# A change to a kernel

A Trainium2 kernel in raw Bass. Each change is traced through the code before it is run; then its result is given, and at the end why.

## The inputs

From the reference program:

~~~python
D_MODEL = 1024
BATCH = 1
SEQ = 256
DEPTH = 4
CHUNK = 64
N_MIXERS = 3
HEAD_DIM = 64
N_HEADS = D_MODEL // HEAD_DIM
FOX_BLOCK = 128
B_LEFT_CHUNKS = 8
REL_CLIP = 128
C_KV_HEADS = N_HEADS // 8
C_GROUP = N_HEADS // C_KV_HEADS
C_WINDOW = 128
C_LEFT_CHUNKS = C_WINDOW // CHUNK - 1
ROPE_THETA = 10000.0
D_FF = 2816
CONV_WIDTH = 3
PLE_DIM = 256
EPS = 1e-6
FORGET_BIAS = 4.0
N_A = (DEPTH + 2) // 3
N_B = (DEPTH + 1) // 3
N_C = DEPTH // 3
kernel_name = "hybrid_streaming_fox_relpos_swa_convffn"
_drawn_inputs = setup_inputs
def setup_inputs(seed: int = 0) -> dict:
    key = jax.random.key(seed)
    ks = jax.random.split(key, 24)
    f32 = jnp.float32
    D = D_MODEL
    nrm = lambda k, shape, s: jax.random.normal(k, shape, f32) * s
    gain = lambda k, shape: 1.0 + 0.05 * jax.random.normal(k, shape, f32)
    c_cols = D + 2 * C_KV_HEADS * HEAD_DIM
    return {
        "x": nrm(ks[0], (BATCH, SEQ, D), 1.0),
        "p": nrm(ks[1], (DEPTH, BATCH, SEQ, PLE_DIM), 1.0),
        "attn_norm": gain(ks[2], (DEPTH, D)),
        "w_in_a": nrm(ks[3], (N_A, D, 3 * D + N_HEADS), D ** -0.5),
        "b_f": FORGET_BIAS + 0.5 * jax.random.normal(ks[4], (N_A, N_HEADS), f32),
        "qn_a": gain(ks[5], (N_A, HEAD_DIM)),
        "kn_a": gain(ks[6], (N_A, HEAD_DIM)),
        "w_in_b": nrm(ks[7], (N_B, D, 3 * D), D ** -0.5),
        "rel_bias": nrm(ks[8], (N_B, 2 * REL_CLIP + 1, N_HEADS), 0.5),
        "qn_b": gain(ks[9], (N_B, HEAD_DIM)),
        "kn_b": gain(ks[10], (N_B, HEAD_DIM)),
        "w_in_c": nrm(ks[11], (N_C, D, c_cols), D ** -0.5),
        "sinks": nrm(ks[12], (N_C, N_HEADS), 0.5),
        "qn_c": gain(ks[13], (N_C, HEAD_DIM)),
        "kn_c": gain(ks[14], (N_C, HEAD_DIM)),
        "w_o": nrm(ks[15], (DEPTH, D, D), D ** -0.5),
        "ffn_norm": gain(ks[16], (DEPTH, D)),
        "w_up": nrm(ks[17], (DEPTH, D, 2 * D_FF), D ** -0.5),
        "conv_w": nrm(ks[18], (DEPTH, CONV_WIDTH, 2 * D_FF), CONV_WIDTH ** -0.5),
        "conv_b": nrm(ks[19], (DEPTH, 2 * D_FF), 0.01),
        "w_down": nrm(ks[20], (DEPTH, D_FF, D), D_FF ** -0.5),
        "ple_norm": gain(ks[21], (DEPTH, D)),
        "w_ple_gate": nrm(ks[22], (DEPTH, D, D), D ** -0.5),
        "w_ple_proj": nrm(ks[23], (DEPTH, PLE_DIM, D), PLE_DIM ** -0.5),
    }
def setup_inputs(seed=0):
    import zlib
    import numpy as np
    out = dict(_drawn_inputs(seed))
    spreads = {}
    factors = {'qn_a': 3.612,
     'kn_a': 4.14,
     'qn_b': 8.0,
     'kn_b': 8.0,
     'sinks': 8.0,
     'qn_c': 8.0,
     'kn_c': 8.0,
     'conv_b': 4.768,
     'ple_norm': 3.917}
    for name, (base, spread) in spreads.items():
        noise = np.random.default_rng([zlib.crc32(name.encode()), seed]).standard_normal(out[name].shape)
        drawn = base * np.exp(spread * noise) if base else spread * noise
        out[name] = __import__('jax').numpy.asarray(drawn.astype(out[name].dtype))
    for name, factor in factors.items():
        out[name] = (out[name] * factor).astype(out[name].dtype)
    return out
~~~

## The kernel

This version passes the check below. Parts that the changes do not touch are left out, as marked.

~~~python
from contextlib import ExitStack
import concourse.bass as bass
from concourse import mybir
import numpy as np
F32 = mybir.dt.float32
F32R = mybir.dt.float32r
ALU = mybir.AluOpType
ACT = mybir.ActivationFunctionType
AX = mybir.AxisListType
P = 128
D = 1024
SEQ = 256
DEPTH = 4
TT = SEQ // P
KC = D // P
HEADS = 16
HD = 64
# ... lines 18 to 21 left out
CHUNK = 64
BIG = 1.0e30
FOX, REL, SWA = 0, 1, 2
MIXER = [i % 3 for i in range(DEPTH)]
UNIT = 2048
HALF = UNIT // 2
# ... lines 28 to 30 left out
ROW_UNITS = 4
DOWN_UNITS = FC // 2
DOWN_TAIL = 3
FIRST_IN, FIRST_O, FIRST_PLE, FIRST_UP, FIRST_DOWN, FIRST_GATE = [], [], [], [], [], []
# ... lines 35 to 44 left out
BLOCKS = {
    FOX: [("q", 0, 2), ("q", 1, 2), ("k", 0, 2), ("k", 1, 2), ("v", 0, 2), ("v", 1, 2)],
    REL: [("q", 0, 2), ("q", 1, 2), ("k", 0, 2), ("k", 1, 2), ("v", 0, 2), ("v", 1, 2)],
    SWA: [("kv", 0, 1), ("q", 0, 2), ("q", 1, 2)],
}
SEQUENCE = {m: [(0, 0), (1, 0), (0, 1), (1, 1)] + [(i, t) for i in range(2, len(b)) for t in range(TT)]
            for m, b in BLOCKS.items()}
FIRST_BLOCK = [sum(len(BLOCKS[m]) for m in MIXER[:i]) for i in range(DEPTH)]
ITEMS = {m: [s for s in SEQUENCE[m] if b[s[0]][0] != "v"] for m, b in BLOCKS.items()}
VS = {m: [s for s in SEQUENCE[m] if "v" in b[s[0]][0]] for m, b in BLOCKS.items()}
FIRST_ITEM = [sum(len(ITEMS[m]) for m in MIXER[:i]) for i in range(DEPTH)]
FIRST_V = [sum(len(VS[m]) for m in MIXER[:i]) for i in range(DEPTH)]
# ... lines 57 to 64 stand in the diff
    def __init__(self, engine, sem):
        self.engine, self.sem, self.n = engine, sem, 0
    def inc(self, ins):
        ins.then_inc(self.sem, 1)
        self.n += 1
    def wait(self):
        self.engine.wait_ge(self.sem, self.n)
# ... lines 72 to 86 left out
def trunk(nc, weights, x_in, p_in, gains, smalls, bf_in, conv, wf_in, rel_in, ident_in, consts_in, out):
    with ExitStack() as ctx:
        sb = lambda name, shape, dt=F32, c=ctx: c.enter_context(nc.sbuf_tensor(name, shape, dt))
        sem = lambda name: ctx.enter_context(nc.semaphore(name))
# ... lines 91 to 94 left out
        tok = sb("tok", [P, TT, D])
        hT_hi = sb("hT_hi", [P, KC, SEQ], F32R)
        hT_lo = sb("hT_lo", [P, KC, SEQ], F32R)
        gain = sb("gain", [P, 2, D])
        ident = sb("ident", [P, P])
# ... lines 100 to 114 left out
        den = sb("den", [P, 2, HEADS])
# ... lines 116 to 129 left out
        kT_hi = sb("kT_hi", [P, HEADS // 2, SEQ], F32R)
        kT_lo = sb("kT_lo", [P, HEADS // 2, SEQ], F32R)
        v_hi = sb("v_hi", [P, TT, D], F32R)
        v_lo = sb("v_lo", [P, TT, D], F32R)
        pT_hi = sb("pT_hi", [P, 2, 2 * SEQ], F32R)
        pT_lo = sb("pT_lo", [P, 2, 2 * SEQ], F32R)
        with ExitStack() as only_fox:
            fz = sb("fz", [HEADS, SEQ], F32, only_fox)
            fe = sb("fe", [HEADS, SEQ], F32, only_fox)
            fmin = sb("fmin", [HEADS, SEQ], F32, only_fox)
        with ExitStack() as only_swa:
            rope_c = sb("rope_c", [P, 512], F32, only_swa)
            rope_s = sb("rope_s", [P, 512], F32, only_swa)
            kdup = sb("kdup", [P, 2, 256], F32, only_swa)
# ... lines 144 to 151 stand in the diff
        acc, aux = bank[:4], bank[4:]
        maskA = consts[:, C_MASKA:C_MASKA + 384]
        maskC = consts[:, C_MASKC:C_MASKC + 384]
        maskB = consts[:, C_MASKB:C_MASKB + CHUNK]
        sel_raw = consts[:, C_SEL:C_SEL + HEADS]
        cos = consts[:, C_COS:C_COS + 64].rearrange("p (t s) -> p t s", t=TT)
# ... lines 158 to 163 stand in the diff
        unit_used = sem("unit_used")
        ident_landed = sem("ident_landed")
        consts_landed = sem("consts_landed")
# ... lines 167 to 171 left out
        rel_landed = [sem("rel_landed0"), sem("rel_landed1")]
# ... lines 173 to 185 left out
        in_done = sem("in_done")
# ... lines 187 to 189 left out
        qn_raw = sem("qn_raw")
        qn_ready = sem("qn_ready")
        qk_tr = sem("qk_tr")
        qkT_hi_ready = sem("qkT_hi_ready")
# ... lines 194 to 200 stand in the diff
        f_ln = sem("f_ln")
        cum_sum = sem("cum_sum")
        cum_hi_ready = sem("cum_hi_ready")
# ... lines 204 to 209 left out
        pn_first = sem("pn_first")
        pn_second = sem("pn_second")
        pt_done = sem("pt_done")
        pt_hi_ready = sem("pt_hi_ready")
# ... lines 214 to 233 left out
        def wait_tile(engine, update, t):
            if t == 0:
                engine.wait_ge(tile_done, update + 1)
            else:
                engine.wait_ge(unit_used, LAST_UNIT[update] + 1)
        def wait_block(engine, L, i, t):
            if t == 0:
                engine.wait_ge(in_done, FIRST_BLOCK[L] + i + 1)
            else:
                engine.wait_ge(unit_used, FIRST_IN[L] + sum(b[2] for b in BLOCKS[MIXER[L]][:i + 1]))
# ... lines 244 to 249 left out
        def item_place(m, n):
            kind, c, _ = BLOCKS[m][ITEMS[m][n][0]]
# ... lines 252 to 254 left out
        def _(sp):
            for t in range(TT):
                sp.dma_start(x[:, t, :], x_in[t * P:(t + 1) * P, :]).then_inc(x_landed[t], 16)
                if t == 0:
                    sp.dma_start(ident[:], ident_in).then_inc(ident_landed, 16)
# ... lines 260 to 276 left out
        def _(act):
            own = Chain(act, act_own)
            def split_hi(u, slot, half, first=False, halves=(0, 1)):
                for q in halves:
# ... lines 281 to 284 left out
                    nc.scalar.activation(w_hi[:, slot, q * HALF:(q + 1) * HALF], w_raw[:, raw, :], ACT.Copy).then_inc(hi_ready, 1)
            def split_next(u):
                if u + RING < UNITS:
                    split_hi(u + RING, u % RING, half_of(u + RING))
# ... lines 289 to 300 left out
            def round_hT(n, t):
                for b in range(2):
                    act.wait_ge(tr_done, 4 * n + 2 * t + b + 1)
                    nc.scalar.activation(hT_hi[:, 4 * b:4 * b + 4, t * P:(t + 1) * P],
                                         acc[2 * t + b][:, :].rearrange("p (c s) -> p c s", c=4),
                                         ACT.Copy).then_inc(hT_hi_ready, 1)
# ... lines 307 to 311 left out
            def norm(n, units, before=None, between=None):
                units = list(units)
# ... lines 314 to 339 left out
            nc.scalar.activation(wf_hi[:], wf_raw[:], ACT.Copy).then_inc(wf_hi_ready, 1)
            nc.scalar.activation(nsink[:], sink, ACT.Copy, scale=-1.0).then_inc(sink_ready, 1)
            act.wait_ge(consts_landed, 16)
            nc.scalar.activation(sel[:], sel_raw, ACT.Copy).then_inc(sel_ready, 1)
            for L in range(DEPTH):
                m = MIXER[L]
# ... lines 346 to 364 stand in the diff
                        n = item0 + it
                        if n >= 2:
                            act.wait_ge(qn_raw, n - 1)
                        nc.scalar.activation(sq[:, n % 2, 0:item_cols(m, it)], src[:, 0:item_cols(m, it)],
                                             ACT.Square, scale=HD ** -0.5).then_inc(sq_ready, 1)
                    if kind == "v":
                        nc.scalar.activation(v_hi[:, t, c * 512:(c + 1) * 512], src[:, :], ACT.Copy).then_inc(v_hi_ready, 1)
                    if kind == "kv":
                        for twice in range(2):
                            ins = nc.scalar.activation(
# ... lines 375 to 387 stand in the diff
                        nc.scalar.activation(cum[0:HEADS, :], fz[:], ACT.Copy).then_inc(cum_hi_ready, 1)
                    if m == FOX and s == 4:
                        k = L // 3
                        act.wait_ge(f_z, k + 1)
                        own.inc(nc.scalar.activation(fe[:], fz[:], ACT.Abs))
                        own.wait()
# ... lines 394 to 401 stand in the diff
                        c0, c1 = (0, P) if qb == 0 else (P, 3 * P)
                        act.wait_ge(s_min, 2 * g + qb + 1)
                        nc.scalar.activation(sc[:, h % SC, c0:c1], sc[:, h % SC, c0:c1], ACT.Exp,
                                             bias=nmax[:, qb, h:h + 1], scale=-1.0,
                                             accum_out=den[:, qb, h:h + 1]).then_inc(p_ready, 1)
                    if m == SWA:
                        nc.scalar.activation(esink[:, :, h], nmax[:, :, h], ACT.Exp, bias=sink[:, h:h + 1]).then_inc(esink_ready, 1)
                def round_pT(h):
                    g = HEADS * L + h
# ... lines 411 to 430 stand in the diff
                    act.wait_ge(unit_used, FIRST_PLE[L] + 1)
                    for b in range(2):
                        nc.scalar.activation(pp[:, 0, b * 512:(b + 1) * 512], aux[b][:, :], ACT.Copy).then_inc(pp_first, 1)
                norm(3 * L + 1, group(L, "o"), between=copy_pp)
                split_next(FIRST_PLE[L])
                def up_unit(u, slot, half, k):
                    b = slot % 2
                    act.wait_ge(unit_used, u + 1)
# ... lines 439 to 449 left out
                    nc.scalar.activation(gT_hi[:, k, :], gate_c[:, b, :], ACT.Copy).then_inc(gT_hi_ready, 1)
# ... lines 451 to 461 left out
        def _(dve):
            own = Chain(dve, dve_own)
            def split_lo(u, slot, half, halves=(0, 1)):
                for q in halves:
                    dve.wait_ge(hi_ready, u * 2 + (q + 1))
                    cols = slice(q * HALF, (q + 1) * HALF)
                    nc.vector.tensor_tensor(w_lo[:, slot, cols], w_raw[:, half(q)[0], :], w_hi[:, slot, cols].bitcast(F32),
                                            ALU.subtract).then_inc(lo_ready, 1)
            def split_next(u):
                if u + RING < UNITS:
                    split_lo(u + RING, u % RING, half_of(u + RING))
# ... lines 473 to 498 left out
            def normalise(n, t):
# ... lines 500 to 504 left out
                nc.vector.scalar_tensor_tensor(tok[:, t, :], x[:, t, :], rstd[:, t:t + 1], gain[:, n % 2, :],
                                               ALU.mult, ALU.mult).then_inc(tok_ready, 1)
            def rest_hT(n, t):
                for b in range(2):
                    dve.wait_ge(hT_hi_ready, 4 * n + 2 * t + b + 1)
                    part = (slice(None), slice(4 * b, 4 * b + 4), slice(t * P, (t + 1) * P))
                    nc.vector.tensor_tensor(hT_lo[part], acc[2 * t + b][:, :].rearrange("p (c s) -> p c s", c=4),
                                            hT_hi[part].bitcast(F32), ALU.subtract).then_inc(hT_ready, 1)
            def norm(n, units, add, between=None):
                units = list(units)
# ... lines 515 to 541 left out
            for L in range(DEPTH):
                m = MIXER[L]
                item0, v0 = FIRST_ITEM[L], FIRST_V[L]
                dve.wait_ge(ps_hi, L + 1)
                nc.vector.tensor_tensor(p_lo[:], p_raw[:], p_hi[:].bitcast(F32), ALU.subtract).then_inc(ps_ready, 1)
                def sum_item(i):
                    n, cols = item0 + i, item_cols(m, i)
                    dve.wait_ge(sq_ready, n + 1)
                    nc.vector.reduce_sum(hsum[:, n % 2, 0:cols // HD],
                                         sq[:, n % 2, 0:cols].rearrange("p (h d) -> p h d", d=HD),
                                         axis=AX.X).then_inc(hsum_ready, 1)
                def scale_item(i):
                    n, cols = item0 + i, item_cols(m, i)
                    blk, t = ITEMS[m][i]
                    dve.wait_ge(hrstd_ready, n + 1)
                    if n >= 2:
                        dve.wait_ge(qk_tr, n - 1)
                    if BLOCKS[m][blk][0] == "kv":
# ... lines 560 to 580 stand in the diff
                        ins = nc.vector.tensor_tensor(v_lo[:, t, cols], src[:, :], v_hi[:, t, cols].bitcast(F32), ALU.subtract)
                    else:
                        for twice in range(2):
                            at = lambda a: a[:, t, 0:256].rearrange("p (h c d) -> p h c d", c=2, d=HD)[:, :, twice, :]
                            ins = nc.vector.tensor_tensor(at(v_lo), src[:, P:2 * P].rearrange("p (h d) -> p h d", d=HD),
                                                          at(v_hi).bitcast(F32), ALU.subtract)
# ... lines 587 to 594 stand in the diff
                    if is_item:
                        sum_item(s)
                    if released:
                        split_next(released.pop(0))
                    if is_item:
                        scale_item(s)
                    if (blk, t) in VS[m]:
# ... lines 602 to 609 stand in the diff
                        nc.vector.tensor_scalar(fz[:], aux[3][0:HEADS, 0:SEQ], bf[:, k:k + 1], None, ALU.add).then_inc(f_z, 1)
                    if m == FOX and s == 5:
                        own.inc(nc.vector.tensor_scalar(fmin[:], fz[:], 0.0, None, ALU.min))
                        own.wait()
                        dve.wait_ge(f_ln, k + 1)
                        nc.vector.tensor_tensor_scan(fz[:], fmin[:], fe[:], 0.0, ALU.add, ALU.subtract).then_inc(cum_sum, 1)
                    if m == FOX and s == 7:
# ... lines 617 to 637 stand in the diff
                            add = rel[:, (h // 4) % 2, h % 4, P * (1 - qb):SEQ]
                        else:
                            add = (maskA if m == FOX else maskC)[:, c0:c1]
                        start = nsink[:, h:h + 1] if m == SWA else 3.0e38
                        nc.vector.tensor_tensor_reduce(out=sc[:, h % SC, c0:c1], in0=aux[h % 2][:, qb * SEQ:qb * SEQ + c1 - c0],
                                                       in1=add, scale=1.0, scalar=start, op0=ALU.add, op1=ALU.min,
                                                       accum_out=nmax[:, qb, h:h + 1]).then_inc(s_min, 1)
                def invert_sums(h):
                    g = HEADS * L + h
                    dve.wait_ge(p_ready, 2 * g + 2)
                    if m == SWA:
                        dve.wait_ge(esink_ready, h + 1)
                        own.inc(nc.vector.tensor_tensor(den[:, :, h], den[:, :, h], esink[:, :, h], ALU.add))
# ... lines 651 to 673 stand in the diff
                    if 1 <= h < HEADS + 1:
                        invert_sums(h - 1)
                    if 2 <= h < HEADS + 2:
# ... lines 677 to 686 stand in the diff
                        nc.vector.tensor_copy(pp[:, 1, b * 512:(b + 1) * 512], aux[2 + b][:, :]).then_inc(pp_second, 1)
                norm(3 * L + 1, group(L, "o"), lambda t: add_tile(3 * L + 1, t), between=copy_pp)
                split_next(FIRST_PLE[L])
                def up_unit(u, slot, half, k):
# ... lines 691 to 693 left out
                    for tap in (1, 0):
                        lag = 2 - tap
                        for side, buf in ((0, gate_c), (1, up_c)):
                            if tap == 0:
                                dve.wait_ge(conv_tap, k * 2 + (2 * FC * L + side + 1))
                            ins = nc.vector.scalar_tensor_tensor(
                                buf[:, b, lag:SEQ], aux[slot][:, side * SEQ:side * SEQ + SEQ - lag],
                                c[:, 4 * side + tap:4 * side + tap + 1], buf[:, b, lag:SEQ], ALU.mult, ALU.add)
                            if tap == 1:
                                ins.then_inc(conv_tap, 1)
                    ins.then_inc(conv_done, 1)
# ... lines 705 to 714 left out
        def _(pool):
            own = Chain(pool, pool_own)
# ... lines 717 to 720 left out
            def load_bias(g4):
                pool.dma_start(rel[:, g4 % 2, :, :], rel_in[:, 4 * g4:4 * g4 + 4, :]).then_inc(rel_landed[g4 % 2], 16)
            def rsqrt(dst, src, width, done):
                own.inc(nc.gpsimd.tensor_scalar(src, src, EPS, None, ALU.add))
                own.wait()
                nc.gpsimd.tensor_tensor(dst, src, neghalf[:, 0:width], ALU.pow).then_inc(done, 1)
# ... lines 727 to 731 left out
            own.wait()
# ... lines 733 to 743 left out
            own.wait()
            for L in range(DEPTH):
                m = MIXER[L]
                item0 = FIRST_ITEM[L]
                if L:
                    pool.wait_ge(unit_used, FIRST_GATE[L - 1])
                    pool.dma_start(p_raw[:], p_in[L]).then_inc(p_landed, 16)
                    pool.wait_ge(unit_used, LAST_UNIT[3 * L - 1])
# ... lines 752 to 756 left out
                for part in (pT_hi, pT_lo):
                    ins = nc.gpsimd.memset(part[:, :, 0:P].bitcast(F32), 0.0)
                    ins.then_inc(zero_ready, 1)
                if m == SWA:
# ... lines 761 to 767 left out
                    own.wait()
                for i, (blk, t) in enumerate(ITEMS[m]):
                    n = item0 + i
                    kind = BLOCKS[m][blk][0]
# ... lines 772 to 776 left out
                    pool.wait_ge(qn_raw, n + 1)
                    if m != SWA:
                        nc.gpsimd.tensor_tensor(item, item, hgain[:, L, which, :].unsqueeze(1).to_broadcast([P, heads, HD]),
                                                ALU.mult).then_inc(qn_ready, 1)
# ... lines 781 to 784 left out
                    own.wait()
# ... lines 786 to 789 left out
                    else:
                        kd = kdup[:, t, :].rearrange("p (h c a d) -> p h c a d", c=2, a=2, d=HD // 2)
                        outs = [kd[:, :, c, :, :] for c in range(2)]
                    for o in outs:
                        own.inc(nc.gpsimd.tensor_tensor(o[:, :, 0, :], rc[:, :, 0, :], rs[:, :, 1, :], ALU.subtract))
                        last = nc.gpsimd.tensor_tensor(o[:, :, 1, :], rc[:, :, 1, :], rs[:, :, 0, :], ALU.add)
                        if o is not outs[-1]:
                            own.inc(last)
# ... lines 798 to 804 stand in the diff
                        load_bias(h // 4 + 1)
# ... lines 806 to 811 stand in the diff
                def up_unit(u, slot, half, k):
                    b = slot % 2
                    pool.wait_ge(silu_done, k + (FC * L + 1))
                    nc.gpsimd.tensor_tensor(gate_c[:, b, :], gate_c[:, b, :], up_c[:, b, :], ALU.mult).then_inc(prod_done, 1)
# ... lines 816 to 822 left out
        def _(pe):
            def three(out_ap, l_hi, l_lo, r_hi, r_lo, start, stop):
                nc.tensor.matmul(out_ap, l_hi, r_hi, start=start, stop=False, skip_group_check=True)
                nc.tensor.matmul(out_ap, l_hi, r_lo, start=False, stop=False, skip_group_check=True)
                return nc.tensor.matmul(out_ap, l_lo, r_hi, start=False, stop=stop, skip_group_check=True)
# ... lines 828 to 835 left out
            def rows_unit(first, k, count, t, left_hi, left_lo, banks):
                slot = (first + k) % RING
                ts = slice(t * P, (t + 1) * P)
                for j in range(2):
                    c = 2 * k + j
                    for l, ws in ((left_hi, (w_hi, w_lo)), (left_lo, (w_hi,))):
                        for w in ws:
                            for b in range(2):
                                col = j * D + b * 512
                                last = nc.tensor.matmul(
                                    banks[2 * t + b][:, :], l[:, c, ts], w[:, slot, col:col + 512],
                                    start=(c == 0 and l is left_hi and w is w_hi),
                                    stop=(c == 2 * count - 1 and l is left_lo), skip_group_check=True)
                return last
            def wait_unit(u):
                pe.wait_ge(lo_ready, u * 2 + 2)
            def second_pass(first, ks, count, left_hi, left_lo, next_norm):
                for k in ks:
                    if k == ks[-1] and next_norm is not None:
                        transpose_tok(next_norm, 0)
                    rows_unit(first, k, count, 1, left_hi, left_lo, acc).then_inc(unit_used, 1)
            pe.wait_ge(ident_landed, 16)
            transpose_tok(0, 0)
            for L in range(DEPTH):
                m = MIXER[L]
                item0 = FIRST_ITEM[L]
                n0 = 3 * L
                def in_unit(i, g, u, t):
                    kind, _, units = BLOCKS[m][i]
                    width = 256 if kind == "kv" else 512
                    chunks = KC // units
                    ts = slice(t * P, (t + 1) * P)
# ... lines 868 to 878 stand in the diff
                            pe.wait_ge(qkT_ready, n - 1)
                        t = ITEMS[m][i][1]
# ... lines 881 to 887 stand in the diff
                for t in range(TT):
                    if t == 1:
                        pe.wait_ge(hT_ready, 4 * n0 + 4)
                    for j, (i, g) in enumerate(pair_units):
                        u = FIRST_IN[L] + j
                        if t == 0:
                            wait_unit(u)
                            if j == (len(pair_units) - 1 if L else 1):
                                transpose_tok(n0, 1)
                        last = in_unit(i, g, u, t)
                        ends = g == BLOCKS[m][i][2] - 1
                        if t == 0 and ends:
# ... lines 900 to 906 stand in the diff
                    for k in range(KC):
                        last = three(aux[3][0:HEADS, 0:SEQ], wf_hi[:, k3, k, :], wf_lo[:, k3, k, :],
# ... lines 909 to 919 stand in the diff
                            last = in_unit(i, g, u, t)
                            if g == BLOCKS[m][i][2] - 1 and t == 0:
# ... lines 922 to 940 stand in the diff
                        dst = aux[h % 2][:, qb * SEQ:(qb + 1) * SEQ]
                        ts = slice(qb * P, (qb + 1) * P)
                        last = three(dst, qT_hi[r, h // 2, ts], qT_lo[r, h // 2, ts], kT_hi[r, kp, :], kT_lo[r, kp, :],
                                     True, m != FOX)
                        if m == FOX:
                            last = nc.tensor.matmul(dst, sel[:, h:h + 1].to_broadcast([P, P]), cum[:, :],
                                                    start=False, stop=True, skip_group_check=True)
                    last.then_inc(s_done, 1)
                def transpose_p(h):
                    g = HEADS * L + h
                    pe.wait_ge(pn_first, g + 1)
                    pe.wait_ge(pn_second, g + 1)
# ... lines 953 to 970 stand in the diff
                                     pT_hi[:, h % 2, ps], pT_lo[:, h % 2, ps], kc == 0, kc == TT - 1)
# ... lines 972 to 990 stand in the diff
                    last = rows_unit(FIRST_PLE[L], 0, 1, t, p_hi, p_lo, aux)
                last.then_inc(unit_used, 1)
                transpose_tok(n0 + 1, 1)
                pe.wait_ge(hT_ready, 4 * (n0 + 1) + 4)
                pe.wait_ge(pp_first, 2 * (L + 1))
                pe.wait_ge(pp_second, 2 * (L + 1))
                def up_unit(u, slot, half, k):
# ... lines 998 to 1005 left out
                    last.then_inc(unit_used, 1)
# ... lines 1007 to 1009 left out
                for k in range(head):
# ... lines 1011 to 1014 left out
                    last.then_inc(unit_used, 1)
# ... lines 1016 to 1021 left out
                pe.wait_ge(hT_ready, 4 * (n0 + 2) + 2)
# ... lines 1023 to 1028 left out
                pe.wait_ge(hT_ready, 4 * (n0 + 2) + 4)
# ... lines 1030 to 1060 left out
def kernel(**inputs):
# ... lines 1062 to 1064 left out
    units = []
    for L, m in enumerate(MIXER):
# ... lines 1067 to 1094 left out
~~~

## The check

Each version is built for the chip and then run in the instruction-level simulator with its race detector on. The run must end, and the outputs must be finite and agree with the reference within bounds. A version can fail by a data race, a semaphore race, a deadlock, NaN or inf, wrong values, a read of memory that it has not written, or a refusal by the build. The simulator fills memory that was never written with NaN and refuses most reads of bytes that still belong to an earlier tile. The race detector takes semaphore waits and drains, with what follows from them, as order. Queue order serves between TensorE's matmuls and transposes, except in the row-tile case below; on another engine it does not order a compute instruction's write after an earlier compute instruction's read, whatever the distance. It also counts as data races, when nothing orders them, two engines on one PSUM bank and 32-partition quadrant, reads included; two matmuls from different row tiles of one tiling mode into one bank and quadrant; and two Pool instructions in which different Q7 cores both read or both write the same 16 partitions, the cores being counted from each operand's start partition. A wait on an engine's compute instruction covers its earlier compute instructions. Most reads of SBUF or PSUM bytes last written under another tensor's name are refused, padding included.

## Change 1, to the kernel above

~~~diff
--- before.py
+++ after.py
@@ -57,8 +57,12 @@
 C_MASKA, C_MASKC, C_MASKB, C_SEL, C_COS, C_SIN, C_END = np.cumsum([0, 384, 384, 64, HEADS, 64, 64]).tolist()
 S_GAIN, S_SINK, S_END = np.cumsum([0, DEPTH * 2 * HD, HEADS]).tolist()
 CUM_LO = 32
-LATE = (4, 6, 8, 10)
+LATE = (5, 7, 9, 11)
+ITEM_STEPS = (4, 6)
+LAG = 3
 LAST_UNIT = [u for L in range(DEPTH) for u in (FIRST_PLE[L] - 1, FIRST_GATE[L] - 1, FIRST_GATE[L] + ROW_UNITS - 1)]
+def last_block(m):
+    return len(BLOCKS[m]) - 1
 def item_heads(m, block):
     return 2 if BLOCKS[m][block][0] == "kv" else 8
 class Chain:
@@ -144,8 +148,8 @@
             rtab = sb("rtab", [P, 2, 2, TT, HD], F32, only_swa)
         with ExitStack() as only_rel:
             rel = sb("rel", [P, 2, 4, SEQ], F32, only_rel)
-        sq = tok[:, 0, :].rearrange("p (b n) -> p b n", b=2)
-        qn = tok[:, 1, :].rearrange("p (b n) -> p b n", b=2)
+        sq = sb("sq", [P, 2, 512])
+        qn = sb("qn", [P, 2, 512])
         SC = 4
         sc = tok[:].rearrange("p t d -> p (t d)")[:, 0:SC * 3 * P].rearrange("p (b n) -> p b n", b=SC)
         bank = [ctx.enter_context(nc.psum_tensor(f"bank{i}", [P, 512], F32)) for i in range(8)]
@@ -158,6 +162,14 @@
         sin = consts[:, C_SIN:C_SIN + 64].rearrange("p (t s) -> p t s", t=TT)
         hgain = small[:, S_GAIN:S_SINK].rearrange("p (l a d) -> p l a d", l=DEPTH, a=2)
         sink = small[:, S_SINK:S_END]
+        def in_bank(m, i, t):
+            return acc[t] if i == last_block(m) else acc[2 * t + i % 2]
+        def item_bank(m, i, n):
+            return acc[ITEMS[m][i][1]] if ITEMS[m][i][0] == last_block(m) else aux[n % 2]
+        def value_bank(pair):
+            return aux[2 + pair % 2]
+        def pt_bank(h):
+            return acc[2 + h % 2]
         raw_landed = [sem(f"raw_landed{i}") for i in range(RAW)]
         hi_ready = sem("hi_ready")
         lo_ready = sem("lo_ready")
@@ -194,7 +206,7 @@
         qkT_ready = sem("qkT_ready")
         v_hi_ready = sem("v_hi_ready")
         v_ready = sem("v_ready")
-        rel_free = sem("rel_free")
+        bias_ready = sem("bias_ready")
         sel_ready = sem("sel_ready")
         f_done = sem("f_done")
         f_z = sem("f_z")
@@ -346,19 +358,18 @@
                 item0, v0 = FIRST_ITEM[L], FIRST_V[L]
                 act.wait_ge(p_landed, 16 * (L + 1))
                 nc.scalar.activation(p_hi[:], p_raw[:], ACT.Copy).then_inc(ps_hi, 1)
-                def copy_items(pair):
-                    for i in (2 * pair, 2 * pair + 1):
+                def copy_items(*items):
+                    for i in items:
                         n = item0 + i
                         act.wait_ge(qk_tr, n + 1)
                         hi, _, c, k = item_place(m, i)
                         t = ITEMS[m][i][1]
                         nc.scalar.activation(hi[:, c:c + k, t * P:(t + 1) * P],
-                                             aux[n % 2][:, 0:k * P].rearrange("p (c s) -> p c s", c=k),
+                                             item_bank(m, i, n)[:, 0:k * P].rearrange("p (c s) -> p c s", c=k),
                                              ACT.Copy).then_inc(qkT_hi_ready, 1)
-                unit = FIRST_IN[L]
-                for s, (i, t) in enumerate(SEQUENCE[m]):
-                    kind, c, units = BLOCKS[m][i]
-                    src = acc[2 * t + i % 2]
+                def evacuate(i, t):
+                    kind, c, _ = BLOCKS[m][i]
+                    src = in_bank(m, i, t)
                     wait_block(act, L, i, t)
                     if kind != "v":
                         it = ITEMS[m].index((i, t))
@@ -375,13 +386,17 @@
                                 v_hi[:, t, 0:256].rearrange("p (h c d) -> p h c d", c=2, d=HD)[:, :, twice, :],
                                 src[:, P:2 * P].rearrange("p (h d) -> p h d", d=HD), ACT.Copy)
                         ins.then_inc(v_hi_ready, 1)
-                    if t == 1:
-                        if i < len(BLOCKS[m]) - 1:
-                            for _ in range(units):
-                                split_next(unit)
-                                unit += 1
-                    if s % 2 and s >= 3 and s - 3 < len(ITEMS[m]):
-                        copy_items((s - 3) // 2)
+                unit = FIRST_IN[L]
+                for s, (i, t) in enumerate(SEQUENCE[m]):
+                    if i == last_block(m) and m != SWA:
+                        break
+                    evacuate(i, t)
+                    if t == 1 and i != last_block(m):
+                        for _ in range(BLOCKS[m][i][2]):
+                            split_next(unit)
+                            unit += 1
+                    if s % 2 and 3 <= s < len(ITEMS[m]) + 3:
+                        copy_items(s - 3, s - 2)
                     if m == FOX and s == 7:
                         act.wait_ge(cum_sum, L // 3 + 1)
                         act.wait_ge(cum_zero, 1)
@@ -394,8 +409,6 @@
                         own.inc(nc.scalar.activation(fe[:], fe[:], ACT.Exp, scale=-1.0))
                         own.wait()
                         nc.scalar.activation(fe[:], fe[:], ACT.Ln, bias=1.0).then_inc(f_ln, 1)
-                if m == SWA:
-                    copy_items(2)
                 def exps(h):
                     g = HEADS * L + h
                     for qb in range(2):
@@ -411,20 +424,24 @@
                     act.wait_ge(pt_done, g + 1)
                     if h >= 2:
                         act.wait_ge(pv_done, g - 1)
-                    nc.scalar.activation(pT_hi[:, h % 2, P:4 * P], aux[2 + h % 2][:, P:4 * P], ACT.Copy).then_inc(pt_hi_ready, 1)
+                    nc.scalar.activation(pT_hi[:, h % 2, P:4 * P], pt_bank(h)[:, P:4 * P], ACT.Copy).then_inc(pt_hi_ready, 1)
                 def round_o(pair):
                     act.wait_ge(pv_done, HEADS * L + 2 * pair + 2)
                     for e in range(2):
                         r = slice(e * HD, (e + 1) * HD)
-                        ins = nc.scalar.activation(hT_hi[r, pair, :], acc[2 + pair % 2][r, e * SEQ:(e + 1) * SEQ], ACT.Copy)
+                        ins = nc.scalar.activation(hT_hi[r, pair, :], value_bank(pair)[r, e * SEQ:(e + 1) * SEQ], ACT.Copy)
                     ins.then_inc(o_hi_ready, 1)
                 for h in range(HEADS + 4):
+                    if 2 <= h < HEADS + 2:
+                        round_pT(h - 2)
                     if h < HEADS:
                         exps(h)
-                    if 2 <= h < HEADS + 2:
-                        round_pT(h - 2)
                     if h >= 5 and h % 2:
                         round_o((h - 5) // 2)
+                    if m == SWA and h in ITEM_STEPS:
+                        copy_items(4 + ITEM_STEPS.index(h))
+                    if m != SWA and h in (3, 4):
+                        evacuate(last_block(m), h - 3)
                     if h in LATE:
                         split_late_hi(L, LATE.index(h))
                 def copy_pp():
@@ -560,21 +577,21 @@
                         dve.wait_ge(v_hi_ready, v0 + VS[m].index((blk, t)) + 1)
                     nc.vector.tensor_tensor(
                         qn[:, n % 2, 0:cols].rearrange("p (h d) -> p h d", d=HD),
-                        acc[2 * t + blk % 2][:, 0:cols].rearrange("p (h d) -> p h d", d=HD),
+                        in_bank(m, blk, t)[:, 0:cols].rearrange("p (h d) -> p h d", d=HD),
                         hrstd[:, n % 2, 0:cols // HD].unsqueeze(2).to_broadcast([P, cols // HD, HD]),
                         ALU.mult).then_inc(qn_raw, 1)
-                def rest_items(pair):
-                    for i in (2 * pair, 2 * pair + 1):
+                def rest_items(*items):
+                    for i in items:
                         n = item0 + i
                         dve.wait_ge(qkT_hi_ready, n + 1)
                         hi, lo, c, k = item_place(m, i)
                         t = ITEMS[m][i][1]
                         part = (slice(None), slice(c, c + k), slice(t * P, (t + 1) * P))
-                        nc.vector.tensor_tensor(lo[part], aux[n % 2][:, 0:k * P].rearrange("p (c s) -> p c s", c=k),
+                        nc.vector.tensor_tensor(lo[part], item_bank(m, i, n)[:, 0:k * P].rearrange("p (c s) -> p c s", c=k),
                                                 hi[part].bitcast(F32), ALU.subtract).then_inc(qkT_ready, 1)
                 def rest_v(blk, t):
                     kind, c, _ = BLOCKS[m][blk]
-                    src = acc[2 * t + blk % 2]
+                    src = in_bank(m, blk, t)
                     dve.wait_ge(v_hi_ready, v0 + VS[m].index((blk, t)) + 1)
                     if kind == "v":
                         cols = slice(c * 512, (c + 1) * 512)
@@ -587,8 +604,14 @@
                     ins.then_inc(v_ready, 1)
                 unit = FIRST_IN[L]
                 for s, (blk, t) in enumerate(SEQUENCE[m]):
+                    if blk == last_block(m):
+                        if m == SWA:
+                            sum_item(s)
+                            if t == 1:
+                                rest_items(s - 3, s - 2)
+                        continue
                     released = []
-                    if t == 1 and blk < len(BLOCKS[m]) - 1:
+                    if t == 1:
                         released = list(range(unit, unit + BLOCKS[m][blk][2]))
                         unit += len(released)
                     is_item = (blk, t) in ITEMS[m]
@@ -602,8 +625,8 @@
                         rest_v(blk, t)
                     for u in released:
                         split_next(u)
-                    if s % 2 and s >= 3 and s - 3 < len(ITEMS[m]):
-                        rest_items((s - 3) // 2)
+                    if s % 2 and 3 <= s < len(ITEMS[m]) + 3:
+                        rest_items(s - 3, s - 2)
                     if m == FOX and s == 3:
                         k = L // 3
                         dve.wait_ge(f_done, k + 1)
@@ -617,21 +640,13 @@
                         dve.wait_ge(cum_hi_ready, k + 1)
                         nc.vector.tensor_tensor(cum[CUM_LO:CUM_LO + HEADS, :], fz[:], cum[0:HEADS, :].bitcast(F32),
                                                 ALU.subtract).then_inc(cum_ready, 1)
-                if m == SWA:
-                    rest_items(2)
-                def negate_bias(g4):
-                    dve.wait_ge(rel_landed[g4 % 2], 16 * (g4 // 2 + 1))
-                    r = rel[:, g4 % 2, :, :]
-                    own.inc(nc.vector.tensor_scalar(r, r, -1.0, None, ALU.mult))
-                    own.wait()
-                    own.inc(nc.vector.tensor_tensor(r[:, :, SEQ - CHUNK:SEQ], r[:, :, SEQ - CHUNK:SEQ],
-                                                    maskB.unsqueeze(1).to_broadcast([P, 4, CHUNK]), ALU.add))
-                    own.wait()
                 def mask_scores(h):
                     g = HEADS * L + h
                     dve.wait_ge(s_done, g + 1)
                     if h >= SC:
                         dve.wait_ge(pt_done, g - SC + 1)
+                    if m == REL:
+                        dve.wait_ge(bias_ready, h + 1)
                     for qb in range(2):
                         c0, c1 = (0, P) if qb == 0 else (P, 3 * P)
                         if m == REL:
@@ -651,23 +666,24 @@
                         own.wait()
                     nc.vector.reciprocal(den[:, :, h], den[:, :, h]).then_inc(rden_ready, 1)
                     dve.wait_ge(rden_ready, g + 1)
+                    if m == SWA:
+                        nc.vector.tensor_scalar(sc[:, h % SC, 0:P], sc[:, h % SC, 0:P], den[:, 0, h:h + 1], None,
+                                                ALU.mult).then_inc(pn_first, 1)
                     nc.vector.tensor_scalar(sc[:, h % SC, P:3 * P], sc[:, h % SC, P:3 * P], den[:, 1, h:h + 1], None,
                                             ALU.mult).then_inc(pn_second, 1)
                 def rest_pT(h):
                     dve.wait_ge(pt_hi_ready, HEADS * L + h + 1)
-                    nc.vector.tensor_tensor(pT_lo[:, h % 2, P:4 * P], aux[2 + h % 2][:, P:4 * P],
+                    nc.vector.tensor_tensor(pT_lo[:, h % 2, P:4 * P], pt_bank(h)[:, P:4 * P],
                                             pT_hi[:, h % 2, P:4 * P].bitcast(F32), ALU.subtract).then_inc(pt_ready, 1)
                 def rest_o(pair):
                     dve.wait_ge(o_hi_ready, HEADS // 2 * L + pair + 1)
                     for e in range(2):
                         r = slice(e * HD, (e + 1) * HD)
-                        ins = nc.vector.tensor_tensor(hT_lo[r, pair, :], acc[2 + pair % 2][r, e * SEQ:(e + 1) * SEQ],
+                        ins = nc.vector.tensor_tensor(hT_lo[r, pair, :], value_bank(pair)[r, e * SEQ:(e + 1) * SEQ],
                                                       hT_hi[r, pair, :].bitcast(F32), ALU.subtract)
                     ins.then_inc(o_ready, 1)
                 if m == SWA:
                     dve.wait_ge(sink_ready, 1)
-                if m == REL:
-                    negate_bias(0)
                 for h in range(HEADS + 4):
                     if h < HEADS:
                         mask_scores(h)
@@ -677,10 +693,14 @@
                         rest_pT(h - 2)
                     if h >= 5 and h % 2:
                         rest_o((h - 5) // 2)
+                    if m == SWA and h in (1, 3):
+                        scale_item(4 + h // 2)
+                    if m == SWA and h in ITEM_STEPS:
+                        rest_items(4 + ITEM_STEPS.index(h))
+                    if m != SWA and h in (3, 4):
+                        rest_v(last_block(m), h - 3)
                     if h in LATE:
                         split_late_lo(L, LATE.index(h))
-                    if m == REL and h % 4 == 2 and h < HEADS - 2:
-                        negate_bias(h // 4 + 1)
                 def copy_pp():
                     dve.wait_ge(unit_used, FIRST_PLE[L] + 1)
                     for b in range(2):
@@ -798,7 +818,17 @@
                     last.then_inc(qn_ready, 1)
                     own.wait()
                     pool.wait_ge(qn_ready, n + 1)
-                for h in range(HEADS):
+                def prepare_bias(h):
+                    if h % 4 == 0:
+                        pool.wait_ge(rel_landed[h // 4 % 2], 16 * (h // 8 + 1))
+                    r = rel[:, h // 4 % 2, h % 4, :]
+                    own.inc(nc.gpsimd.tensor_scalar(r, r, -1.0, None, ALU.mult))
+                    own.wait()
+                    nc.gpsimd.tensor_tensor(r[:, SEQ - CHUNK:SEQ], r[:, SEQ - CHUNK:SEQ], maskB, ALU.add).then_inc(bias_ready, 1)
+                if m == REL:
+                    for h in range(2):
+                        prepare_bias(h)
+                for h in range(0 if m != SWA else HEADS, HEADS):
                     g = HEADS * L + h
                     if m == REL and h in (4, 8):
                         pool.wait_ge(s_min, 2 * g)
@@ -806,6 +836,8 @@
                     pool.wait_ge(rden_ready, g + 1)
                     nc.gpsimd.tensor_scalar(sc[:, h % SC, 0:P], sc[:, h % SC, 0:P], den[:, 0, h:h + 1], None,
                                             ALU.mult).then_inc(pn_first, 1)
+                    if m == REL and h + 2 < HEADS:
+                        prepare_bias(h + 2)
                 norm_rstd(3 * L + 1)
                 if L + 1 < DEPTH:
                     load_gain(3 * L + 3)
@@ -868,11 +900,11 @@
                     for c in range(chunks):
                         k = chunks * g + c
                         col = slice(c * width, (c + 1) * width)
-                        last = three(acc[2 * t + i % 2][:, 0:width], hT_hi[:, k, ts], hT_lo[:, k, ts],
+                        last = three(in_bank(m, i, t)[:, 0:width], hT_hi[:, k, ts], hT_lo[:, k, ts],
                                      w_hi[:, u % RING, col], w_lo[:, u % RING, col], k == 0, k == KC - 1)
                     return last
-                def transpose_items(pair):
-                    for i in (2 * pair, 2 * pair + 1):
+                def transpose_items(*items):
+                    for i in items:
                         n = item0 + i
                         pe.wait_ge(qn_ready, n + 1)
                         if n >= 2:
@@ -881,7 +913,7 @@
                         doubled = item_place(m, i)[3] == 2
                         for c in range(2 if doubled else 4):
                             src = kdup[:, t, c * P:(c + 1) * P] if doubled else qn[:, n % 2, c * P:(c + 1) * P]
-                            last = nc.tensor.transpose(aux[n % 2][:, c * P:(c + 1) * P], src, ident[:])
+                            last = nc.tensor.transpose(item_bank(m, i, n)[:, c * P:(c + 1) * P], src, ident[:])
                         last.then_inc(qk_tr, 1)
                 pair_units = [(i, g) for i in range(2) for g in range(BLOCKS[m][i][2])]
                 pe.wait_ge(hT_ready, 4 * n0 + 2)
@@ -900,7 +932,7 @@
                             last.then_inc(in_done, 1)
                         if t == 1:
                             last.then_inc(unit_used, 1)
-                transpose_items(0)
+                transpose_items(0, 1)
                 if m == FOX:
                     k3 = L // 3
                     pe.wait_ge(wf_ready, 1)
@@ -909,11 +941,13 @@
                                      hT_hi[:, k, :], hT_lo[:, k, :], k == 0, k == KC - 1)
                     last.then_inc(f_done, 1)
                 u = FIRST_IN[L] + len(pair_units)
-                for i in range(2, len(BLOCKS[m])):
-                    if BLOCKS[m][i - 2][0] != "v":
-                        pe.wait_ge(qn_raw, item0 + ITEMS[m].index((i - 2, 1)) + 1)
-                    if "v" in BLOCKS[m][i - 2][0]:
-                        pe.wait_ge(v_ready, FIRST_V[L] + VS[m].index((i - 2, 1)) + 1)
+                def wait_read(i, t):
+                    if BLOCKS[m][i][0] != "v":
+                        pe.wait_ge(qn_raw, item0 + ITEMS[m].index((i, t)) + 1)
+                    if "v" in BLOCKS[m][i][0]:
+                        pe.wait_ge(v_ready, FIRST_V[L] + VS[m].index((i, t)) + 1)
+                for i in range(2, last_block(m)):
+                    wait_read(i - 2, 1)
                     for g in range(BLOCKS[m][i][2]):
                         wait_unit(u)
                         for t in range(TT):
@@ -922,19 +956,34 @@
                                 last.then_inc(in_done, 1)
                         last.then_inc(unit_used, 1)
                         u += 1
-                    if 2 * (i - 1) + 1 < len(ITEMS[m]):
-                        transpose_items(i - 1)
+                    if 2 * i <= len(ITEMS[m]):
+                        transpose_items(2 * i - 2, 2 * i - 1)
+                def last_piece(j):
+                    i, t = last_block(m), j % 2
+                    if j < 2:
+                        wait_read(i - 1 if (i - 1) % 2 == t else i - 2, 0)
+                    if t == 0:
+                        wait_unit(u + j // 2)
+                    last = in_unit(i, j // 2, u + j // 2, t)
+                    if j == 2:
+                        last.then_inc(in_done, 1)
+                    if t == 1:
+                        last.then_inc(unit_used, 1)
                 if m == SWA:
-                    transpose_items(2)
+                    for j in range(4):
+                        last_piece(j)
+                    transpose_items(2, 3)
                 if m == FOX:
                     pe.wait_ge(sel_ready, 1)
                     pe.wait_ge(cum_ready, L // 3 + 1)
-                pe.wait_ge(qkT_ready, item0 + len(ITEMS[m]))
+                pe.wait_ge(qkT_ready, item0 + (8 if m != SWA else 4))
                 pe.wait_ge(zero_ready, 2 * (L + 1))
                 def scores(h):
                     g = HEADS * L + h
                     if h >= 2:
                         pe.wait_ge(s_min, 2 * (g - 1))
+                    if m == SWA and h == 8:
+                        pe.wait_ge(qkT_ready, item0 + 6)
                     r = slice((h % 2) * HD, (h % 2) * HD + HD)
                     kp = h // 8 if m == SWA else h // 2
                     for qb in range(2):
@@ -953,18 +1002,18 @@
                     if h >= 2:
                         pe.wait_ge(pt_ready, g - 1)
                     for at, c in ((1, 2), (2, 0), (3, 1)):
-                        last = nc.tensor.transpose(aux[2 + h % 2][:, at * P:(at + 1) * P], sc[:, h % SC, c * P:(c + 1) * P], ident[:])
+                        last = nc.tensor.transpose(pt_bank(h)[:, at * P:(at + 1) * P], sc[:, h % SC, c * P:(c + 1) * P], ident[:])
                     last.then_inc(pt_done, 1)
                 def values(h):
                     g = HEADS * L + h
                     pair = h // 2
                     pe.wait_ge(pt_ready, g + 1)
-                    if h == 0:
-                        pe.wait_ge(v_ready, FIRST_V[L] + len(VS[m]))
+                    if h in (0, 8):
+                        pe.wait_ge(v_ready, FIRST_V[L] + (len(VS[m]) if m == SWA else 2 + h // 4))
                     if h % 2 == 0 and pair >= 2:
                         pe.wait_ge(o_ready, HEADS // 2 * L + pair - 1)
                     vc = (h // 8 if m == SWA else pair) * P
-                    dst = acc[2 + pair % 2][:, (h % 2) * SEQ:(h % 2 + 1) * SEQ]
+                    dst = value_bank(pair)[:, (h % 2) * SEQ:(h % 2 + 1) * SEQ]
                     for kc in range(TT):
                         ps = slice(SEQ * (1 - kc), SEQ * (2 - kc))
                         last = three(dst, v_hi[:, kc, vc:vc + P], v_lo[:, kc, vc:vc + P],
@@ -972,19 +1021,27 @@
                     last.then_inc(pv_done, 1)
                 def o_unit(k):
                     wait_unit(FIRST_O[L] + k)
+                    if k == 0:
+                        pe.wait_ge(v_ready, FIRST_V[L] + len(VS[m]))
                     pe.wait_ge(o_ready, HEADS // 2 * L + 2 * k + 2)
                     return rows_unit(FIRST_O[L], k, ROW_UNITS, 0, hT_hi, hT_lo, acc)
-                for h in range(HEADS + 3):
-                    if h < HEADS:
-                        scores(h)
+                scores(0)
+                for h in range(HEADS + LAG):
                     if 2 <= h < HEADS + 2:
                         transpose_p(h - 2)
-                    if h >= 3:
-                        values(h - 3)
+                    if h + 1 < HEADS:
+                        scores(h + 1)
+                    if h >= LAG:
+                        values(h - LAG)
+                    if m == SWA and h in ITEM_STEPS:
+                        transpose_items(4 + ITEM_STEPS.index(h))
+                    if m != SWA and h < 4:
+                        last_piece(h)
                     if h in (9, 13, 17):
                         o_unit((h - 9) // 4)
+                rows_unit(FIRST_O[L], 0, ROW_UNITS, 1, hT_hi, hT_lo, acc).then_inc(unit_used, 1)
                 o_unit(ROW_UNITS - 1).then_inc(tile_done, 1)
-                second_pass(FIRST_O[L], list(range(ROW_UNITS)), ROW_UNITS, hT_hi, hT_lo, n0 + 1)
+                second_pass(FIRST_O[L], list(range(1, ROW_UNITS)), ROW_UNITS, hT_hi, hT_lo, n0 + 1)
                 wait_unit(FIRST_PLE[L])
                 pe.wait_ge(ps_ready, L + 1)
                 for t in range(TT):
~~~

### Trace

1. Hunks in order.
- Constants: `LATE` becomes (5,7,9,11); `ITEM_STEPS`, `LAG` and `last_block` are new.
- `sq`, `qn` leave `tok` for tensors of their own, 4 KiB each per partition.
- Bank helpers: last block in acc[0], acc[1]; SWA items 4, 5 in acc[t]; value products in aux[2], aux[3]; P transposes in acc[2], acc[3].
- Semaphore `rel_free` goes, `bias_ready` comes.
- ACT: `evacuate`, loop break, `round_pT` before `exps`, late evacuation at h=3,4.
- DVE: same deferral, SWA scaling at h=1,3, `pn_first` in SWA; `negate_bias` removed.
- Pool: `prepare_bias`; head loop empty in SWA.
- PE: `last_piece`, scores one step ahead, `rows_unit(..., 0, ..., 1)` before `o_unit(3)`.

2. Space and names. Growth is 8 KiB per partition; ring depths and several tensors are in left-out lines, so no total can be formed. Both new tensors are written (ACT into `sq`, DVE into `qn`) before any read, and the shape [P,2,512] equals the old view's. `rel_free` has no use in the printed lines; the bias reload waits on `s_min` instead.

3. FOX projection, layer 0. Blocks 0..4 use acc[2t+i%2]. ACT breaks at s=10 and copies at s=3,5,7,9 items (0,1),(2,3),(4,5),(6,7). DVE matches. PE transposes (0,1), then for i=2,3,4 items (2,3),(4,5),(6,7). `qkT_ready` >= 8 is reached. The forget-gate work at s=3,4,5,7 precedes the break.

4. Is acc[0] or acc[1] still being read when `last_piece` writes it? With i=5, j=0: `(i - 1) % 2 == t` selects block 4, t=0, in acc[0], and waits v_ready 1. With j=1: block 3, t=0, in acc[1], waits qn_raw 7. In both cases the DVE read follows the ACT read through v_hi_ready or the hrstd chain. SWA, i=2: j=0 waits block 0 (both qn_raw and v_ready), j=1 waits block 1 at t=0. These are exactly the previous occupants.

5. Last-block handoff. PE j=0..3 run at h=0..3; j=2 raises in_done, j=1 and j=3 raise unit_used. ACT evacuates t=0 at h=3 and t=1 at h=4; DVE `rest_v` follows v_hi_ready 3, 4. `values(0)` needs v_ready 2 and `values(8)` needs 4, matching columns 512 onward. `o_unit(0)` at h=9 rewrites acc[0], acc[1] only after all four v_ready.

6. Can `round_o` overwrite hT while `last_piece` reads it? Pair 0 waits pv_done 2, given by `values(1)` at PE h=4, after `last_piece(3)`. TensorE matmuls complete in program order according to the Trainium skill's TensorE page. The first overwrite is therefore late enough.

7. Swapped banks. `transpose_p(0)` writes acc[2]: it waits pn_second, a DVE instruction after DVE's reads of block 4 t=1 and block 3 t=1, which themselves follow ACT's. `values(0)` writes aux[2] after pt_ready, which covers the f_z read of aux[3] and older DVE and ACT reads. Pair 2 reuses aux[2] behind o_ready 1. No old reader remains on either side.

8. Deadlock in the shifted loop, trip h=4. PE `transpose_p(2)` needs DVE invert(2) at step 3; `scores(5)` needs s_min of head 3; `values(1)` needs rest_pT(1) at DVE step 3. ACT `round_pT(2)` needs pt_done 3 and pv_done 1 (PE step 3), then `exps(4)` needs mask(4), which needs `scores(4)` from PE step 3. Every edge points to an earlier step or an earlier place in the step. At h=18, `values(15)` needs rest_pT(15) at DVE step 17.

9. SWA items 4, 5. ACT writes `sq` behind qn_raw n-1; DVE sums at s=4,5, scales at h=1,3 behind hrstd and qk_tr. Pool's item loop waits qn_raw, and in SWA DVE waits for no later Pool head work. PE transposes at h=4,6 into acc[0], acc[1] behind qn_ready, so the projection reads are over. `scores(8)` is issued at PE h=7 and waits qkT_ready item0+6, raised at DVE h=6. DVE mask(7) needs `scores(7)`, issued at h=6, and `transpose_p(3)`, issued at h=5. The cycle suspected there does not form.

10. `pn_first` now has two incrementing engines. Pool's layer-1 total is met by a PE wait before PE raises layer-2 s_done, on which DVE's increments depend; the change back in layer 3 is ordered similarly. No wait can be met by the wrong increment. DVE's new write of `sc` waits p_ready and its own rden_ready; its reuse four heads later waits pt_done.

11. Bias. One removed wait is DVE's rel_landed. Pool's `prepare_bias` waits it at h=0,4,8,12 with 16, 16, 32, 32. Pool step 4 waits s_min for heads 0..3 and reloads slot 0; `prepare_bias(8)` comes at step 6. Step 8 reloads slot 1 after heads 4..7, and head 12 is prepared at step 10. DVE's mask(h) waits bias_ready h+1; the preparation for h is at Pool step h-2 behind rden of h-2, so no cycle. Loads of groups 0 and 1 are in left-out lines.

12. Does Pool read `maskB` before the constants land? ACT waits consts_landed before layer 0, and layer-0 sq_ready to hsum_ready to Pool carries that order. Operands are SBUF fp32 starting at partition 0; the in-place second operation follows `own.wait()`. DVE reads only after bias_ready, with the same arithmetic as before.

13. Output projection. acc[2], acc[3] take k=0 of t=1 after `values(15)` has waited pt_ready 16, so transposes there are read. c=0 sets start; k=1..3 accumulate. unit_used for the first o unit follows both its tiles. `LATE` from h=5 on needs the last block's units, released by PE h=1 and h=3; the exact split lines are left out. All four units of the first pair are held together, so the ring has at least four slots, and any O unit that depends on a late split is prepared by DVE step 11 or earlier, ahead of its use.

14. Weighing. No race, cycle or value change was found. The riskiest new access is the last-block matmul into acc[0] and acc[1] during attention, closed by `wait_read(i - 1 if (i - 1) % 2 == t else i - 2, 0)`, with `o_unit`'s v_ready wait on the far side. The open doubt is the 8 KiB of SBUF. The forecast is that the version passes.

Verdict before the run: it passes the check (chance of passing: 82 in 100).

### Result

The version read memory that it had not written, or went out of bounds.

~~~text
RuntimeError: Attempt to read data for sbuf tensor fz (id: 49) accessed memory that's potentially conflicting with
  - sq (line 93, 
~~~

## Trying a fix

The message refuses a read of `fz` (id 49) because its bytes conflict with `sq`; line 93 belongs to `sq` and is the `sb` helper in the patched numbering. The rest is cut. `fz`, `fe` and `fmin` live in `only_fox`, which closes, so `only_swa` and `only_rel` reuse its addresses. The change's `sb("sq", [P, 2, 512])` comes after all three stacks close, so it takes that space again, yet `sq` is live under every mixer. In FOX, DVE writes `fz` at s=3, and ACT writes `sq` for later items before `fz` is last read. `qn` has the same slip, against the SWA tables and `rel`. The repair must supply bytes free during the items and apart from `sc`. Allocating above the stacks would add 8 KiB to an unknown total. Columns 512 to 1023 of `v_hi` and `v_lo` are idle then: SWA uses 0:256, and elsewhere only the deferred last block fills them.

~~~diff
--- before.py
+++ after.py
@@ -149,6 +149,6 @@
         with ExitStack() as only_rel:
             rel = sb("rel", [P, 2, 4, SEQ], F32, only_rel)
-        sq = sb("sq", [P, 2, 512])
-        qn = sb("qn", [P, 2, 512])
+        sq = v_hi[:, :, D // 2:D].bitcast(F32)
+        qn = v_lo[:, :, D // 2:D].bitcast(F32)
         SC = 4
         sc = tok[:].rearrange("p t d -> p (t d)")[:, 0:SC * 3 * P].rearrange("p (b n) -> p b n", b=SC)
~~~

No allocation now follows the closed stacks, so `fz`, the rope tables and `rel` keep their bytes, and space does not grow. The last value block lands at h=3 and 4, behind `in_done` and `s_done`, which follow PE's wait for all eight items; the next layer's items follow the value products. The risks are a build objection to F32 writes in F32R tensors, though `pT_hi` already takes such a memset, and a fault in the attention loop hidden so far. Chance of passing: 74 in 100.

The patched version was refused by the build.

~~~text
DOES NOT COMPILE: [INTERNAL_ERROR] [NCC_INLA001] Unhandled exception with message: === BIR verification failed ===
Reason: Instruction output is consumed by FP32r matmult I-6949 but is not rounded to FP32r
Instruction: I-153
Opcode: Activation
Instruction Source: (Activation: I-153)Source Kernel "kernel:"File "kernel.py",line 379
Output index: 0
Argument AP:
Access Pattern: [[2048,128],[1,512]]
Offset: 512
Memory Location: {v_hi}@SB<0,190464>(128x8192)#Internal DebugInfo: <v_hi||[128, 2, 1024]>
[cut]
~~~

### A second try, on top of the first

The first cause stands untested: the build stops before any run. The first patch fell short because the verifier demands rounded FP32r output from every producer of bytes that an FP32r matmul consumes. I-153, an Activation, writes 512 columns of `v_hi` at offset 512 unrounded; that is the square into `sq`. The message also gives `v_hi` at 190464, 8192 bytes wide. Assuming allocation in printed order, `pT_lo` ends at 215040 and the 8192-byte overlay at 223232. The 224 KiB active size is 229376, so 6144 bytes likely remain: room for one 4096-byte tensor, not two. Only `qn` needs its own: DVE scales SWA items 4 and 5 at h=1 and 3, among `sc` writes. `sum_item(5)` precedes `rest_items(2, 3)`, whose `qkT_ready` PE awaits before `scores(0)`, so `sq` can return to `tok`.

~~~diff
--- before.py
+++ after.py
@@ -138,4 +138,5 @@
         pT_hi = sb("pT_hi", [P, 2, 2 * SEQ], F32R)
         pT_lo = sb("pT_lo", [P, 2, 2 * SEQ], F32R)
+        qn = sb("qn", [P, 2, 512])
         with ExitStack() as only_fox:
             fz = sb("fz", [HEADS, SEQ], F32, only_fox)
@@ -149,6 +150,5 @@
         with ExitStack() as only_rel:
             rel = sb("rel", [P, 2, 4, SEQ], F32, only_rel)
-        sq = v_hi[:, :, D // 2:D].bitcast(F32)
-        qn = v_lo[:, :, D // 2:D].bitcast(F32)
+        sq = tok[:, 0, :].rearrange("p (b n) -> p b n", b=2)
         SC = 4
         sc = tok[:].rearrange("p t d -> p (t d)")[:, 0:SC * 3 * P].rearrange("p (b n) -> p b n", b=SC)
~~~

`qn` now lies below the overlay, so `fz`, the SWA tables and `rel` keep their bytes, and no F32 write touches a matmul operand. `sq` ends its life before `mask_scores(0)`, which waits `s_done` and so follows every sum. The likely top is 215040 + 4096 + 8192 = 227328, 2048 below 229376. The risks are a lower allocator limit and a fault in the shifted attention loop that no run has reached. Chance of passing: 80 in 100.

The patched version passed the check.

The run confirms that separate bytes for `qn` and the old view for `sq` pass together; neither hunk was run alone, and the patched version was not run on a chip. It cures the fault and gives up a tensor for `sq`. "every producer" is false, and so is "no F32 write touches a matmul operand": the FP32 memset of `part[:, :, 0:P].bitcast(F32)` also feeds the matmuls and was built. The allocation order and the limit stay inferred. The first try's "apart from `sc`" asks too much for `sq`: its old view shares bytes with `sc`, and in each layer the sums that read it precede the first write of `sc`.

## Why change 1 failed

The code shows the rule: a scope that has closed gives its bytes to later `sb` calls, so a tensor that is live while a name of such a scope is still used must get other bytes, for instance by being opened before the scope. The old views in `tok` kept these bytes apart. The build's message on the first patch gives another rule: an activation that the verifier counts as feeding an FP32r matmul must round its output. By the code the rounded value copy overwrites these squares before a matmul reads their columns, and the verifier still refused them.

A chip would be harmed, by the code (not run). At s=4 the squares of item 4 and `fz` are both live on 16 partitions: whichever write lands last destroys either `fz` before `Abs` or the first half of the squares there before `sum_item`.

The trace in hindsight. Step 2 fell short at "Both new tensors are written (ACT into `sq`, DVE into `qn`) before any read". It checked only the new tensors' own reads and never asked who reads those bytes under another name. The `with ExitStack() as only_fox:` block closes above the two new `sb` lines, and `sb` defaults to `ctx`, which shows the reuse before any run.

Its "Growth is 8 KiB per partition" is wrong for the peak. The two tensors take 8 KiB from a base where the `only_swa` set (4 × 2 KiB) and `rel` (8 KiB) already reached 8 KiB, so the printed lines show no rise. The doubt weighed in step 14, space, was therefore misplaced, and its "No race, cycle or value change was found" reported a search that had missed this overlap; the matmul that it called the riskiest new access was not at fault. Steps 3, 9 and 11 followed the gate work, the SWA items and the bias without asking which bytes `sq` and `qn` share with them. The patched version keeps that matmul as it was.

To carry over. When a tensor is added, or a view becomes a tensor of its own, find where its allocation stands relative to scoped allocations that have already closed, and list which of their names share its bytes and are still used while it is live.
